# Transformer layer: two gated FFNs around latent attention and window pooling

A Trainium2 kernel in Tile, and a series of changes to it. Each change is traced through the code, then its result is given.

The kernel runs one layer over 272 tokens: a gated feed-forward block, a mixer that joins latent attention over 16 heads with windowed mean pooling, and a second feed-forward block, all kept in SBUF. Each product with a weight matrix is split into float32r high and low parts, and `W.take` hands out weight tiles that the sync queue loads and the scalar and vector engines divide ahead of use. Each weight tile taken calls `later.tick()`, and `later` issues deferred vector, scalar and GpSimd steps after a set number of such ticks, so that they fall between matmuls. Large buffers share nine slots of tag "S", matmul outputs share eight PSUM banks of tag "ps", and the attention loop reuses two-entry rings such as `p_r` and `pt_r`. Reads and writes of one buffer are synchronised in the order in which the code issues them, so a step deferred too long is ordered after the reader that needed it.

## The inputs

The reference program's inputs, by name, type and shape:

~~~text
x: float32 [1, 256, 2048]
meta_tokens: float32 [16, 2048]
norm_ffn1_pre: float32 [1, 2048]
norm_ffn1_post: float32 [1, 2048]
ffn1_w_gu: float32 [1, 2048, 11264]
ffn1_w_down: float32 [1, 5632, 2048]
norm_mix_pre: float32 [1, 2048]
norm_mix_post: float32 [1, 2048]
w_in: float32 [1, 2048, 6208]
pool_w: float32 [1, 4, 256, 256]
pool_scale: float32 [1, 1024]
w_pool_o: float32 [1, 1024, 2048]
q_a_norm: float32 [1, 512]
w_q_b: float32 [1, 512, 3072]
kv_a_norm: float32 [1, 512]
w_kv_b: float32 [1, 512, 4096]
w_mla_o: float32 [1, 2048, 2048]
w_out: float32 [1, 2048, 2048]
norm_ffn2_pre: float32 [1, 2048]
norm_ffn2_post: float32 [1, 2048]
ffn2_w_gu: float32 [1, 2048, 11264]
ffn2_w_down: float32 [1, 5632, 2048]
~~~

## The kernel

This version passes the check below.

~~~python
import math
from contextlib import ExitStack
import numpy as np
import concourse.bass as bass
import concourse.tile as tile
from concourse import mybir
F32 = mybir.dt.float32
F32R = mybir.dt.float32r
AF = mybir.ActivationFunctionType
ALU = mybir.AluOpType
P = 128
DM = 2048
NMETA = 16
L = 272
R = 256
KD = DM // P
DFF = 5632
KF = DFF // P
HEADS = 16
EPS = 1e-6
SCALE = 192.0 ** -0.5
WINDOWS = (2, 4, 8, 16)
CH, PT = 8, 4
RAW, HL = 5, 6
WARM = (3, 7)
GAP, SPACE = 4, 12
G_F1PRE, G_F1POST, G_MPRE, G_MPOST, G_F2PRE, G_F2POST = (16 * i for i in range(6))
G_PS, G_QA, G_KVA = 96, 104, 108
NG = 112
C_COS, C_SIN, C_MASK, C_KPE, C_FREE = 0, 272, 544, 960, 1232
SLOT = KD * L
class Nothing:
    def __getattr__(self, name):
        return self
    def __getitem__(self, key):
        return self
    def __call__(self, *args, **kwargs):
        return self
    def __enter__(self):
        return self
    def __exit__(self, *args):
        return False
class Weights:
    def __init__(self, nc, raw, parts, src, order, tick):
        self.nc, self.raw, self.parts, self.src, self.tick = nc, raw, parts, src, tick
        self.plan = order
        self.total = 0 if order is None else -(-len(order) // CH)
        self.order = []
        self.loaded, self.split = {}, {}
        self.n_loaded = self.n_split = 0
    def load(self, upto):
        while self.n_loaded < min(upto, self.total):
            c = self.n_loaded
            t = self.raw.tile([P, CH * P], F32, tag="raw", name=f"raw{c}")
            step = PT * P if c == 0 else CH * P
            for a in range(0, CH * P, step):
                self.nc.sync.dma_start(t[:, a : a + step], self.src[c, :, a : a + step])
            self.loaded[c] = t
            self.n_loaded += 1
    def divide(self, upto):
        nc = self.nc
        n = PT * P
        while self.n_split < min(upto, self.total * CH // PT):
            p = self.n_split
            c, half = divmod(p, CH // PT)
            t = self.loaded[c][:, half * n : (half + 1) * n]
            hi = self.parts.tile([P, n], F32R, tag="hi", name=f"hi{p}")
            lo = self.parts.tile([P, n], F32R, tag="lo", name=f"lo{p}")
            nc.scalar.activation(hi, t, AF.Copy)
            nc.vector.tensor_tensor(lo, t, hi.bitcast(F32), op=ALU.subtract)
            self.split[p] = (hi, lo)
            self.n_split += 1
    def take(self, *tiles):
        n = len(tiles)
        room = PT - len(self.order) % PT
        if room < n:
            self.order += [None] * room
        at = len(self.order)
        self.order += tiles
        if self.plan is None:
            return Nothing(), Nothing()
        assert self.plan[at : at + n] == list(tiles)
        p, j = divmod(at, PT)
        self.load((p + HL - 1) * PT // CH + RAW)
        self.divide(p + min(HL - 1, p // 2 + 2))
        for _ in tiles:
            self.tick()
        hi, lo = self.split[p]
        s = slice(j * P, (j + n) * P)
        return hi[:, s], lo[:, s]
class Later:
    def __init__(self):
        self.now, self.due = 0, []
    def __call__(self, *steps):
        at = self.now
        for delay, run in steps:
            at += delay
            self.due.append((at, run))
        self.due.sort(key=lambda d: d[0])
    def tick(self):
        self.now += 1
        while self.due and self.due[0][0] <= self.now:
            self.due.pop(0)[1]()
    def flush(self):
        while self.due:
            self.due.pop(0)[1]()
def build(nc, tc, ctx, hT, wsrc, gains_d, const_d, tables_d, out, order):
    mm = nc.tensor.matmul
    act = nc.scalar.activation
    dve = nc.vector
    pool_e = nc.gpsimd
    keep = ctx.enter_context(tc.tile_pool(name="keep", bufs=1))
    raw = ctx.enter_context(tc.tile_pool(name="raw", bufs=RAW))
    parts = ctx.enter_context(tc.tile_pool(name="parts", bufs=HL))
    big = ctx.enter_context(tc.tile_pool(name="big", bufs=9))
    tmp = ctx.enter_context(tc.tile_pool(name="tmp", bufs=6))
    psum = ctx.enter_context(tc.tile_pool(name="psum", bufs=8, space=bass.MemoryType.PSUM))
    later = Later()
    W = Weights(nc, raw, parts, wsrc, order, later.tick)
    def slot(cols, dt, name):
        t = big.tile([P, SLOT], dt, tag="S", name=name)
        return t[:, :cols]
    def slot3(n, m, dt, name):
        return slot(n * m, dt, name).rearrange("p (a b) -> p a b", a=n)
    def bank(name):
        return psum.tile([P, 512], F32, tag="ps", name=name)
    def temp(name):
        return tmp.tile([P, L], F32, tag="tmp", name=name)
    h = slot3(KD, L, F32, "h")
    gains = keep.tile([P, NG], F32, tag="gains", name="gains")
    const = keep.tile([P, 2 * P], F32, tag="const", name="const")
    nc.scalar.dma_start(gains, gains_d)
    zero = temp("zero")
    dve.memset(zero, 0.0)
    act(zero[:, P : P + 1], zero[:, :1], AF.Copy)
    for a, n, c in ((0, 1, 1), (1, 1, 2), (2, 2, 4), (4, 2, RAW)):
        nc.sync.dma_start(h[:, a : a + n, :], hT[:, a : a + n, :])
        W.load(c)
    pool_e.dma_start(const, const_d)
    ident, ones = const[:, :P], const[:, P:]
    eps = keep.tile([P, 2], F32, tag="eps", name="eps")
    pool_e.memset(eps[:, 0:1], EPS)
    pool_e.memset(eps[:, 1:2], 4 * EPS)
    acc = keep.tile([P, L], F32, tag="acc", name="acc")
    rs = keep.tile([P, L], F32, tag="rs", name="rs")
    small = keep.tile([P, 16], F32, tag="small", name="small")
    def gain(col, k):
        return gains[:, col + k : col + k + 1]
    class Two:
        def __init__(self, n, T, name, src=None):
            self.T, self.at = T, 16 * T
            self.s = [src or slot(self.at, F32R, f"{name}{i}") for i in range(-(-n // 8))]
            self.s = [a[:, : self.at].rearrange("p (a b c) -> p a b c", a=8, b=2) for a in self.s]
        def hi(self, k, t=None):
            return self.s[k // 8][:, k % 8, 0, self.T - (t or self.T) :]
        def lo(self, k, t=None):
            return self.s[k // 8][:, k % 8, 1, self.T - (t or self.T) :]
        def both(self, k, t):
            return self.s[k // 8][:, k % 8, :, self.T - t :]
    def mm3(o, w, x, first, last):
        (wh, wl), (xh, xl) = w, x
        mm(o, wh, xh, start=first, stop=False)
        mm(o, wh, xl, start=False, stop=False)
        mm(o, wl, xh, start=False, stop=last)
    def mm_wide(b, w, x, k, first, last):
        mm(b.rearrange("p (b c) -> p b c", b=2), w[0], x.both(k, R), start=first, stop=last,
           skip_group_check=True)
        mm(b[:, :R], w[1], x.hi(k, R), start=False, stop=last, skip_group_check=True)
    def join(b, s):
        act(s, b[:, R:], AF.Copy)
        return GAP, lambda: dve.tensor_tensor(s, b[:, :R], s, op=ALU.add)
    def warm(n, x=ident):
        b = bank("warm")
        for _ in range(n):
            mm(b[:, :P], x[:, :P], x[:, :P], start=True, stop=True)
    def rms_sums(sources, T, n, half=False):
        b = bank("rms")
        tt = (0, P, L - P)[: 3 if T == L else 2]
        m, c0 = len(tt), 400
        for i, s in enumerate(sources):
            for j, t0 in enumerate(tt):
                mm(b[:, c0 + j : c0 + j + 1], s[:, t0 : t0 + P], ones[:, :1],
                   start=i == 0 and j == 0, stop=i == len(sources) - 1, skip_group_check=True)
        sd = tmp.tile([P, 4], F32, tag="sd", name="sd", bufs=2)
        f = 4 if half else 1
        act(sd[:, :m], b[:, c0 : c0 + m], AF.Sqrt, scale=f / n, bias=eps[:, f // 4 : f // 4 + 1])
        dve.reciprocal(sd[:, :m], sd[:, :m])
        return b, sd
    def rms_spread(b, sd, T):
        for j, (t0, c) in enumerate(((0, 0), (P, 0), (L - P, P - NMETA))[: 3 if T == L else 2]):
            mm(b[:, t0 + c : t0 + P], sd[:, j : j + 1].to_broadcast([P, P]), ident[:, c:],
               start=True, stop=True)
    def rms(sources, T, n, half=False, wait=(0, 0)):
        b, sd = rms_sums(sources, T, n, half)
        warm(wait[0])
        rms_spread(b, sd, T)
        warm(wait[1])
        return b
    def squares(src, T, j, last=False):
        if j == 0:
            act(acc[:, :T], src, AF.Square)
            return []
        s = temp("sq")
        act(s[:, :T], src, AF.Square)
        if last:
            return [s]
        pool_e.tensor_tensor(acc[:, :T], acc[:, :T], s[:, :T], op=ALU.add)
        return []
    def load_table(func=AF.Sqrt):
        act(small[:, 15:16], eps[:, 0:1], func)
    class Stream:
        def __init__(self, T, g, update):
            self.T, self.g, self.update = T, g, update
            self.x = Two(KD, T, "x")
            self.last = []
        def step(self, s):
            k, T = s + 1, self.T
            todo = self.update(k + 1) if k + 1 < KD else ()
            if 0 <= k < KD:
                src, g, hi = h[:, k, L - T :], gain(self.g, k), self.x.hi(k)
                act(hi, src, AF.Copy, scale=g)
            for f in todo:
                f()
            if 0 <= k < KD:
                dve.scalar_tensor_tensor(self.x.lo(k), src, g, hi.bitcast(F32),
                                         op0=ALU.mult, op1=ALU.subtract)
                self.last = squares(src, T, k, k == KD - 1)
        def scale(self):
            b, sd = rms_sums([acc] + self.last, self.T, DM)
            def spread():
                rms_spread(b, sd, self.T)
                dve.tensor_copy(rs[:, : self.T], b[:, : self.T])
            return spread
    def products(names, n_k, x, T, wave, evac, stream=None, hooks={}, narrow=()):
        wide = [T == R and i not in narrow for i in range(len(names))]
        def part(i, k, b):
            t = T[i] if isinstance(T, list) else T
            w = W.take((names[i][0], k, names[i][1]))
            if wide[i]:
                mm_wide(b, w, x, k, k == 0, k == n_k - 1)
            else:
                mm3(b[:, :t], w, (x.hi(k, t), x.lo(k, t)), k == 0, k == n_k - 1)
        banks = [bank(f"w{i}") for i in range(wave)]
        if stream:
            stream.step(-2)
            stream.step(-1)
            W.divide(1)
        for k in range(n_k if wave else 0):
            if stream:
                stream.step(k)
                if k == n_k - 1:
                    spread = stream.scale()
            if k in hooks:
                hooks[k]()
            for i in range(wave):
                part(i, k, banks[i])
        if stream:
            spread()
        for i in range(wave):
            later((1 + SPACE * i, lambda i=i: evac(i, banks[i], wide[i])))
        for i in range(wave, len(names)):
            b = bank("m")
            for k in range(n_k):
                part(i, k, b)
            evac(i, b, wide[i])
    def post(names, n_k, x, T, g_post, half, wave, wait):
        t = slot3(KD, T, F32, "t")
        last = []
        def evac(j, b, wide):
            def rest():
                last.extend(squares(s, T, j, j == KD - 1))
                act(t[:, j, :], s, AF.Copy, scale=gain(g_post, j))
            if wide:
                s = temp("sum")[:, :R]
                later(join(b, s), (GAP, rest))
            else:
                s = b[:, :T]
                rest()
        products(names, n_k, x, T, wave, evac, narrow=(KD - 1,))
        later.flush()
        return t, rms([acc] + last, T, DM, half, wait)
    def advance(t, b, T, g_pre):
        def update(k):
            hk = h[:, k, L - T :]
            e = pool_e if k > 1 else dve
            return (lambda: dve.tensor_tensor(t[:, k, :], t[:, k, :], b[:, :T], op=ALU.mult),
                    lambda: e.tensor_tensor(hk, hk, t[:, k, :], op=ALU.add))
        return Stream(T, g_pre, update)
    def ffn(x, w_gu, w_down, g_post, wait):
        T = x.T
        a = Two(KF, T, "a")
        names = [(w_gu, j // 2 + (KF if j % 2 else 0)) for j in range(2 * KF)]
        gate = {}
        def evac(i, b, wide):
            j = i // 2
            u = temp("gu")[:, :T]
            scale = lambda src: dve.tensor_tensor(u, src, rs[:, :T], op=ALU.mult)
            if wide:
                first = (join(b, u), (0, lambda: scale(u)))
            else:
                scale(b[:, :T])
                first = ()
            if i % 2 == 0:
                gate[j] = u
                later(*first, (GAP, lambda: act(u, u, AF.Silu)))
                return
            hi, lo = a.hi(j), a.lo(j)
            later(*first, (GAP, lambda: dve.tensor_tensor(u, u, gate.pop(j), op=ALU.mult)),
                  (GAP, lambda: act(hi, u, AF.Copy)),
                  (GAP, lambda: dve.tensor_tensor(lo, u, hi.bitcast(F32), op=ALU.subtract)))
        products(names, KD, x.x, T, 6, evac, x)
        later.flush()
        load_table()
        return post([(w_down, j) for j in range(KD)], KF, a, T, g_post, True, 0, wait)
    warm(14, zero)
    def arrive(k):
        if k % 2 or not 2 <= k <= 10:
            return ()
        return (lambda: pool_e.dma_start(h[:, k + 4 : k + 6, :], hT[:, k + 4 : k + 6, :]),)
    t, b = ffn(Stream(L, G_F1PRE, arrive), "ffn1_w_gu", "ffn1_w_down", G_F1POST, WARM)
    x = advance(t, b, L, G_MPRE)
    MA = slot(SLOT, F32, "MA")
    pool_e.dma_start(MA[:, :C_KPE], tables_d)
    cos, sin, mask = MA[:, C_COS:C_SIN], MA[:, C_SIN:C_MASK], MA[:, C_MASK:C_KPE]
    kpe = MA[:, C_KPE:C_FREE]
    ckv = MA[:, C_FREE : C_FREE + 4 * L].rearrange("p (a b) -> p a b", a=4)
    cq = MA[:, C_FREE + 4 * L : C_FREE + 4 * L + 4 * R].rearrange("p (a b) -> p a b", a=4)
    kr = MA[:, C_FREE + 4 * L + 4 * R : C_FREE + 5 * L + 4 * R]
    CB = slot(8 * L + 8 * R, F32R, "CB")
    ckvh, ckvl = (CB[:, i * 4 * L : (i + 1) * 4 * L] for i in range(2))
    cq2 = CB[:, 8 * L : 8 * L + 8 * R].rearrange("p (a b c) -> p a b c", a=4, b=2)
    U = slot(10 * L, F32, "U")
    u = U[:, : 8 * L].rearrange("p (a b) -> p a b", a=8)
    win = [U[:, (8 + i) * L : (9 + i) * L] for i in range(2)]
    D = Two(8, R, "D")
    def rotate(o, src, s, T, lo):
        c = slice(L - T, L)
        r = temp("rot")
        def cross(q):
            a, z = 32 * q, 32 * (q ^ 1)
            dve.tensor_tensor(r[a : a + 32, :T], src[z : z + 32, :T], sin[z : z + 32, c], op=ALU.mult)
        later(*[(1, lambda q=q: cross(q)) for q in range(4)],
              (1, lambda: dve.tensor_tensor(o, src[:, :T], cos[:, c], op=ALU.mult)),
              (1, lambda: dve.tensor_tensor(o, o, r[:, :T], op=ALU.add)))
    def norm_small(src, T, g, hi, lo):
        st, last = {}, []
        def sums():
            st["b"], st["sd"] = rms_sums([acc] + last, T, 512)
        def scale(j):
            dve.tensor_tensor(src[:, j, :], src[:, j, :], st["b"][:, :T], op=ALU.mult)
        def high(j):
            act(hi(j), src[:, j, :], AF.Copy, scale=gain(g, j))
        def low(j):
            dve.scalar_tensor_tensor(lo(j), src[:, j, :], gain(g, j), hi(j).bitcast(F32),
                                     op0=ALU.mult, op1=ALU.subtract)
        later(*[(2 if j else 0, lambda j=j: last.extend(squares(src[:, j, :], T, j, j == 3))) for j in range(4)])
        later((14, sums), (6, lambda: rms_spread(st["b"], st["sd"], T)), (3, lambda: scale(0)))
        for j in range(4):
            if j:
                later((23 + j, lambda j=j: scale(j)))
            later((27 + 3 * j, lambda j=j: high(j)), (4, lambda j=j: low(j)))
    def windows(j):
        w = WINDOWS[j // 2]
        s = u[:, j, :]
        n, i = 1, 0
        while n < w:
            o = win[i]
            pool_e.tensor_tensor(o[:, 2 * n - 1 : L], s[:, 2 * n - 1 : L], s[:, n - 1 : L - n], op=ALU.add)
            s, n, i = o, 2 * n, 1 - i
        d = temp("d")
        def mean():
            dve.scalar_tensor_tensor(d[:, :R], s[:, NMETA:], 1.0 / w, u[:, j, NMETA:],
                                     op0=ALU.mult, op1=ALU.subtract)
        def high():
            act(D.hi(j), d[:, :R], AF.Copy)
        def low():
            dve.tensor_tensor(D.lo(j), d[:, :R], D.hi(j).bitcast(F32), op=ALU.subtract)
        later((9, mean), (2, high), (2, low))
    names = [("w_in", ("kv", j)) for j in range(4)] + [("w_in", ("kr", 0))]
    names += [("w_in", ("q", j)) for j in range(4)] + [("w_in", ("u", j)) for j in range(8)]
    width = [L] * 5 + [R] * 4 + [L] * 8
    def evac_in(i, b, wide):
        T = width[i]
        to = ([ckv[:, j, :] for j in range(4)] + [kr] + [cq[:, j, :] for j in range(4)]
              + [u[:, j, :] for j in range(8)])[i]
        dve.tensor_tensor(to, b[:, :T], rs[:, L - T :], op=ALU.mult)
        if i == 5:
            rotate(kpe, kr, 0, L, 0)
        if i == 10:
            norm_small(ckv, L, G_KVA, lambda j: ckvh[:, j * L : (j + 1) * L],
                       lambda j: ckvl[:, j * L : (j + 1) * L])
        if i == 12:
            norm_small(cq, R, G_QA, lambda j: cq2[:, j, 0, :], lambda j: cq2[:, j, 1, :])
        if i >= 9:
            windows(i - 9)
    products(names, KD, x.x, width, 6, evac_in, x)
    zp = slot3(KD, R, F32, "zp")
    zm = slot3(KD, R, F32, "zm")
    names = [("w_in", ("gp" if i < KD else "gm", i % KD)) for i in range(2 * KD)]
    Y = {}
    def evac_gate(i, b, wide):
        z = (zp if i < KD else zm)[:, i % KD, :]
        later(join(b, z), (0, lambda: dve.tensor_tensor(z, z, rs[:, NMETA:], op=ALU.mult)),
              (GAP, lambda: act(z, z, AF.Sigmoid)))
        if i == 8:
            Y["all"] = slot(SLOT, F32R, "Y")
            Y["y"] = Two(8, R, "y", Y["all"])
        if 8 <= i < 16:
            g, m = divmod(i - 8, 2)
            c = bank("pool")
            for k in range(2):
                mm3(c[:, :R], W.take(("pool_w", (g, k), m)), (D.hi(2 * g + k), D.lo(2 * g + k)), k == 0, k == 1)
            j, s = i - 8, gain(G_PS, i - 8)
            hi, lo = Y["y"].hi(j), Y["y"].lo(j)
            act(hi, c[:, :R], AF.Copy, scale=s)
            later((2, lambda: dve.scalar_tensor_tensor(lo, c[:, :R], s, hi.bitcast(F32),
                                                       op0=ALU.mult, op1=ALU.subtract)))
        if i == 17:
            rest = Y["all"][:, 16 * R :]
            pool_e.memset(rest.bitcast(F32), 0.0)
            for part, e in ((0, pool_e), (1, dve)):
                src = CB[:, 4 * L * part : 4 * L * (part + 1)].rearrange("p (a b) -> p a b", a=4)
                dst = rest[:, 64 + 16 * part : 64 + 16 * part + P].rearrange("p (a b) -> p a b", a=4)
                later((4, lambda e=e, dst=dst, src=src: e.tensor_copy(
                    dst[:, :, :NMETA], src[:, :, L - NMETA :].bitcast(F32))))
    products(names, KD, x.x, R, 0, evac_gate)
    later.flush()
    load_table(AF.Exp)
    yp, tail = Y["y"], Y["all"][:, 16 * R :]
    o2 = Two(HEADS, R, "o")
    QK = slot(SLOT, F32, "QK")
    at = [0]
    def ring(n, cols):
        r = []
        for _ in range(n):
            r.append(QK[:, at[0] : at[0] + cols])
            at[0] += cols
        assert at[0] <= SLOT
        return r
    q_r, k_r, qp_r, p_r, pt_r = ring(2, R), ring(2, L), ring(2, R), ring(2, 432), ring(2, 640)
    for pt in pt_r:
        pool_e.memset(pt[:, :P], 0.0)
    v_r = [MA[:, C_FREE + i * 1536 : C_FREE + (i + 1) * 1536].rearrange("p (a b) -> p a b", a=3)
           for i in range(2)]
    def proj_q(i):
        b = bank("q")
        for k in range(4):
            mm3(b[:, :R], W.take(("w_q_b", k, ("n", i))), (cq2[:, k, 0, :], cq2[:, k, 1, :]), k == 0, k == 3)
        act(q_r[i % 2], b[:, :R], AF.Copy)
    def proj_k(i):
        b = bank("k")
        for k in range(4):
            s = slice(k * L, (k + 1) * L)
            mm3(b[:, :L], W.take(("w_kv_b", k, ("k", i))), (ckvh[:, s], ckvl[:, s]), k == 0, k == 3)
        act(k_r[i % 2], b[:, :L], AF.Copy)
    def proj_qr(i):
        b = bank("qr")
        for k in range(4):
            mm3(b[:, :R], W.take(("w_q_b", k, ("r", i))), (cq2[:, k, 0, :], cq2[:, k, 1, :]), k == 0, k == 3)
        rotate(qp_r[i % 2], b, 0, R, 0)
    def proj_v(g):
        bs = [bank(f"v{i}") for i in range(3)]
        for k in range(4):
            wh, wl = W.take(*[("w_kv_b", k, ("v", 4 * g + j)) for j in range(4)])
            for part in range(2):
                h_, l_ = (CB[:, o : o + P] for o in (i * 4 * L + k * L + part * P for i in range(2)))
                mm(bs[part], h_, wh, start=k == 0, stop=False)
                mm(bs[part], h_, wl, start=False, stop=False)
                mm(bs[part], l_, wh, start=False, stop=k == 3)
            c = tail[:, 32 * k : 32 * k + P]
            mm(bs[2], c, wh, start=k == 0, stop=False)
            mm(bs[2], c, wl, start=False, stop=k == 3)
        for part in range(3):
            act(v_r[g % 2][:, part, :], bs[part], AF.Copy)
    def scores(i):
        b = bank("s")
        hp = 64 * (i % 2)
        q, k, qp = q_r[i % 2], k_r[i % 2], qp_r[(i // 2) % 2]
        for c, t0, n in ((0, 0, 144), (144, P, L)):
            mm(b[:, c : c + n], q[:, t0 : t0 + P], k[:, :n], start=True, stop=False)
            mm(b[:, c : c + n], qp[hp : hp + 64, t0 : t0 + P], kpe[hp : hp + 64, :n], start=False, stop=True)
        p = p_r[i % 2]
        st = tmp.tile([P, 6], F32, tag="st", name="st", bufs=2)
        blocks = list(enumerate(((0, 144), (144, L))))
        def greatest():
            for j, (c, n) in blocks:
                dve.tensor_tensor_reduce(p[:, c : c + n], b[:, c : c + n], mask[:, c : c + n], scale=1.0,
                                         scalar=-3.0e38, op0=ALU.add, op1=ALU.max, accum_out=st[:, j : j + 1])
            dve.tensor_scalar_mul(st[:, 2:4], st[:, 0:2], -SCALE)
        def exponents():
            for j, (c, n) in blocks:
                act(p[:, c : c + n], p[:, c : c + n], AF.Exp, scale=SCALE, bias=st[:, 2 + j : 3 + j],
                    accum_out=st[:, 4 + j : 5 + j])
        def shares():
            dve.reciprocal(st[:, 4:6], st[:, 4:6])
            dve.tensor_scalar_mul(p[:, 416:], p[:, 400:416], st[:, 5:6])
            for j, (c, n) in blocks:
                dve.tensor_scalar_mul(p[:, c : c + n], p[:, c : c + n], st[:, 4 + j : 5 + j])
        later((2, greatest), (3, exponents), (2, shares))
    def turn(i):
        b = bank("pt")
        p = p_r[i % 2]
        for c, a, n in ((P, 272, P), (2 * P, 0, P), (3 * P, 144, P), (0, 336, 96), (0, P, NMETA)):
            nc.tensor.transpose(b[:n, c : c + P], p[:, a : a + n], ident)
        pt = pt_r[i % 2]
        act(pt[:, P : 4 * P], b[:, P:], AF.Copy)
        dve.tensor_copy(pt[:NMETA, :P], b[:NMETA, :P])
        dve.tensor_copy(pt[64:96, 4 * P :], b[64:96, :P])
    def values(i):
        b = bank("o")
        v, pt = v_r[(i // 4) % 2], pt_r[i % 2]
        c = slice((i % 4) * P, (i % 4 + 1) * P)
        mm(b[:, :R], v[:, 0, c], pt[:, R : 2 * R], start=True, stop=False, skip_group_check=True)
        mm(b[:, :R], v[:, 1, c], pt[:, :R], start=False, stop=False, skip_group_check=True)
        mm(b[:, P:R], v[64:96, 2, c], pt[64:96, 4 * P :], start=False, stop=True, skip_group_check=True)
        hi, lo = o2.hi(i), o2.lo(i)
        act(hi, b[:, :R], AF.Copy)
        later((2, lambda: dve.tensor_tensor(lo, b[:, :R], hi.bitcast(F32), op=ALU.subtract)))
    def pool_out(m, ks, b):
        for k in ks:
            mm3(b[:, :R], W.take(("w_pool_o", k, m)), (yp.hi(k), yp.lo(k)), k == 0, k == 7)
        if ks[-1] == 7:
            dve.tensor_tensor(zp[:, m, :], b[:, :R], zp[:, m, :], op=ALU.mult)
    proj_qr(0)
    proj_q(0)
    proj_k(0)
    proj_v(0)
    for i in range(HEADS):
        scores(i)
        g = i // 4 + 1
        if i + 1 < HEADS:
            proj_q(i + 1)
            proj_k(i + 1)
        if i % 2 == 0 and i + 2 < HEADS:
            proj_qr(i // 2 + 1)
        if i % 4 == 1 and g < 4:
            proj_v(g)
        b = bank("po")
        pool_out(i, range(4), b)
        if i + 1 < HEADS:
            turn(i)
        pool_out(i, range(4, 8), b)
        if i + 1 < HEADS:
            values(i)
    y = Two(KD, R, "y")
    def evac_mla(m, b, wide):
        z, s = zm[:, m, :], temp("sum")[:, :R]
        def gated():
            dve.tensor_tensor(z, s, z, op=ALU.mult)
            pool_e.tensor_tensor(z, z, zp[:, m, :], op=ALU.add)
        later(join(b, s), (0, gated), (GAP + 3, lambda: act(y.hi(m), z, AF.Copy)),
              (GAP, lambda: dve.tensor_tensor(y.lo(m), z, y.hi(m).bitcast(F32), op=ALU.subtract)))
    last = HEADS - 1
    products([("w_mla_o", m) for m in range(KD)], HEADS, o2, R, 2, evac_mla,
             hooks={3: lambda: turn(last), 8: lambda: values(last)})
    later.flush()
    load_table()
    t, b = post([("w_out", m) for m in range(KD)], KD, y, R, G_MPOST, False, 6, WARM)
    t, b = ffn(advance(t, b, R, G_F2PRE), "ffn2_w_gu", "ffn2_w_down", G_F2POST, (0, 0))
    for a, n, e in ((0, 1, dve), (1, 1, dve), (3, 1, pool_e), (2, 1, dve), (4, 2, dve), (8, 1, pool_e), (6, 2, dve),
                    (9, 2, dve), (11, 1, pool_e), (12, 2, dve), (15, 1, pool_e), (14, 1, dve)):
        o, f = t[:, a : a + n, :], (b if e is dve else rs)[:, :R]
        if n > 1:
            f = f[:, None, :].to_broadcast([P, n, R])
        else:
            f = f[:, None, :]
        e.tensor_tensor(o, o, f, op=ALU.mult)
        e.tensor_tensor(o, o, h[:, a : a + n, NMETA:], op=ALU.add)
        nc.sync.dma_start(out[:, a : a + n, :], o)
        if a == 0:
            act(rs[:, :R], b[:, :R], AF.Copy)
    return W.order
def columns(name, m):
    a = np.arange(P)
    if name == "w_in":
        kind, j = m
        if kind == "kr":
            return 2048 + a % 64
        return {"u": 0, "q": 1024, "kv": 1536, "gp": 2112, "gm": 4160}[kind] + j * P + a
    if name == "w_q_b":
        kind, i = m
        if kind == "n":
            return i * 192 + a
        return (2 * i + a // 64) * 192 + P + a % 64
    if name == "w_kv_b":
        kind, i = m
        return i * 256 + (P if kind == "v" else 0) + a
    return m * P + a
def constants():
    f = np.float32
    pos = np.arange(L, dtype=f)
    inv = (f(10000.0) ** (-np.arange(0, 64, 2, dtype=f) / f(64))).astype(f)
    ang = (pos[:, None] * inv[None, :]).astype(f)
    cos, sin = np.cos(ang).T.astype(f), np.sin(ang).T.astype(f)
    mask = np.zeros((P, 416), f)
    q = np.arange(P)[:, None]
    mask[:, :144][np.arange(144)[None, :] > q + 16] = -1e30
    mask[:, 144:][np.arange(L)[None, :] > q + 144] = -1e30
    tables = np.concatenate([np.tile(cos, (4, 1)), np.tile(np.concatenate([sin, -sin]), (2, 1)), mask], 1)
    const = np.concatenate([np.eye(P, dtype=f), np.ones((P, P), f)], 1)
    return const, np.ascontiguousarray(tables)
def kernel(**inputs):
    import concourse.bacc as bacc
    from concourse.bass_utils import run_bass_kernel_spmd
    a = {k: np.asarray(v) for k, v in inputs.items()}
    dry = ExitStack()
    none = Nothing()
    order = build(none, none, dry, none, none, none, none, none, none, None)
    n = -(-len(order) // CH)
    w = np.zeros((n, P, CH, P), np.float32)
    for i, key in enumerate(order):
        if key is None:
            continue
        name, k, m = key
        src = a[name][0]
        if name == "pool_w":
            g, k = k
            src = src[g]
        c = columns(name, m)
        rows = src[k * P : (k + 1) * P]
        w[i // CH, :, i % CH, :] = rows[:, c[0] : c[0] + P] if c[-1] - c[0] == P - 1 and c[64] == c[0] + 64 else rows[:, c]
    hT = np.concatenate([a["meta_tokens"], a["x"][0]], 0).T.reshape(KD, P, L).transpose(1, 0, 2)
    gains = [a[k][0].reshape(-1, P).T for k in (
        "norm_ffn1_pre", "norm_ffn1_post", "norm_mix_pre", "norm_mix_post", "norm_ffn2_pre",
        "norm_ffn2_post", "pool_scale", "q_a_norm", "kv_a_norm")]
    const, tables = constants()
    arrays = {
        "hT": np.ascontiguousarray(hT), "w": w.reshape(n, P, CH * P),
        "gains": np.ascontiguousarray(np.concatenate(gains, 1)), "const": const, "tables": tables,
    }
    nc = bacc.Bacc("TRN2", target_bir_lowering=False, num_devices=1)
    args = [nc.dram_tensor(k, v.shape, F32, kind="ExternalInput").ap() for k, v in arrays.items()]
    out = nc.dram_tensor("out", (P, KD, R), F32, kind="ExternalOutput").ap()
    with tile.TileContext(nc) as tc, tc.manual_schedule(), ExitStack() as ctx:
        build(nc, tc, ctx, *args, out, order)
    r = run_bass_kernel_spmd(nc, [arrays], core_ids=[0])
    got = r.results[0]["out"]
    return np.ascontiguousarray(got.transpose(2, 1, 0)).reshape(1, R, DM)
~~~

## The check

Each version is built for the chip and then run in the instruction-level simulator with its race detector on. The run must end, and the outputs must be finite and agree with the reference within bounds. A version can fail by a data race (a PSUM bank conflict among them), a semaphore race, a deadlock, NaN or inf, wrong values, a read of memory that it has not written, or a refusal by the build. The simulator fills memory that was never written with NaN and refuses most reads of bytes that still belong to an earlier tile. Tile gives a tile its slot at its first write; tiles of one tag take their slots in the order in which the code first writes them, while other ready work may be reordered; a deadlock over slots is found when the kernel is built.

## Change 1, to the kernel above

~~~diff
--- before.py
+++ after.py
@@ -527,21 +527,20 @@
     proj_v(0)
     for i in range(HEADS):
         scores(i)
-        g = i // 4 + 1
+        if i:
+            values(i - 1)
         if i + 1 < HEADS:
             proj_q(i + 1)
             proj_k(i + 1)
         if i % 2 == 0 and i + 2 < HEADS:
             proj_qr(i // 2 + 1)
-        if i % 4 == 1 and g < 4:
-            proj_v(g)
+        if i and i % 4 == 0:
+            proj_v(i // 4)
         b = bank("po")
-        pool_out(i, range(4), b)
+        pool_out(i, range(6), b)
         if i + 1 < HEADS:
             turn(i)
-        pool_out(i, range(4, 8), b)
-        if i + 1 < HEADS:
-            values(i)
+        pool_out(i, range(6, 8), b)
     y = Two(KD, R, "y")
     def evac_mla(m, b, wide):
         z, s = zm[:, m, :], temp("sum")[:, :R]
~~~

The change runs `values(i - 1)` right after `scores(i)`, calls `proj_v(i // 4)` at the first head of each later group, and splits `pool_out` six and two around `turn(i)`. Two things are to be checked: whether `v_r` holds the right group's values at each `values` call, and whether `pt_r[i % 2]` keeps head i's transposed shares until `values(i)` has read them.

`proj_v(0)` fills `v_r[0]` before the loop. At i = 4 the code issues `values(3)`, which reads `v_r[0]`, and then `proj_v(1)`, which writes `v_r[1]`; its first reader is `values(4)` at i = 5. At i = 8 `values(7)` reads `v_r[1]`, and `proj_v(2)` then writes `v_r[0]`, last read by `values(3)` four iterations before. At i = 12 `proj_v(3)` writes `v_r[1]` for heads 12 to 15. Each `values` call therefore finds its own group.

`turn(i)` issues its three copies into `pt_r[i % 2]` on the spot. `values(i)` follows `scores(i + 1)`; `turn(i + 1)` writes the other entry, and `turn(i + 2)` comes one iteration after `values(i)`. The shares it transposes are due 2 + 3 + 2 = 7 ticks after `scores(i)`, and at least 4 + 4 + 6 = 14 takes precede `turn(i)`. Head 15 has eight `pool_out` takes before `turn(last)` at hook 3, and `values(last)` is hook 8. The shares stay in place until they are read.

Verdict: it passes the check.

Result: the version passed the check.

## Change 2, to the kernel above

~~~diff
--- before.py
+++ after.py
@@ -133,10 +133,9 @@
     zero = temp("zero")
     dve.memset(zero, 0.0)
     act(zero[:, P : P + 1], zero[:, :1], AF.Copy)
-    for a, n, c in ((0, 1, 1), (1, 1, 2), (2, 2, 4), (4, 2, RAW)):
+    for a, n, c in ((0, 1, 1), (1, 1, 2), (2, 2, 4), (4, 4, RAW)):
         nc.sync.dma_start(h[:, a : a + n, :], hT[:, a : a + n, :])
         W.load(c)
-    pool_e.dma_start(const, const_d)
     ident, ones = const[:, :P], const[:, P:]
     eps = keep.tile([P, 2], F32, tag="eps", name="eps")
     pool_e.memset(eps[:, 0:1], EPS)
@@ -312,11 +311,12 @@
         later.flush()
         load_table()
         return post([(w_down, j) for j in range(KD)], KF, a, T, g_post, True, 0, wait)
-    warm(14, zero)
+    warm(10, zero)
     def arrive(k):
-        if k % 2 or not 2 <= k <= 10:
+        if k % 2 or not 4 <= k <= 10:
             return ()
-        return (lambda: pool_e.dma_start(h[:, k + 4 : k + 6, :], hT[:, k + 4 : k + 6, :]),)
+        return (lambda: nc.scalar.dma_start(const, const_d) if k == 4 else None,
+                lambda: pool_e.dma_start(h[:, k + 4 : k + 6, :], hT[:, k + 4 : k + 6, :]),)
     t, b = ffn(Stream(L, G_F1PRE, arrive), "ffn1_w_gu", "ffn1_w_down", G_F1POST, WARM)
     x = advance(t, b, L, G_MPRE)
     MA = slot(SLOT, F32, "MA")
~~~

The change loads columns 4 to 7 of `h` in one sync transfer, moves the `const` load to the scalar queue inside `arrive`, and shortens the first `warm` to ten matmuls. Two things are to be checked: whether `const` is loaded before the first read of `ident` or `ones`, and whether the initial loop and `arrive` together load every column of `h` before `Stream.step` reads it.

`Stream.step(s)` sets `k = s + 1` and calls `self.update(k + 1)`, so `arrive(4)` runs in `step(2)`, and its first lambda issues the one `const` load there. Before it, `warm(10, zero)` multiplies `zero`, and the default `x=ident` is only a view. `ones` is first read by `rms_sums`, which `stream.scale()` calls when `k == n_k - 1`, at 15; `ident` is first read by `rms_spread`, called through `spread()` after the loop. Both reads are issued thirteen steps or more after the load and depend on it.

The initial loop now has the pairs (0, 1), (1, 1), (2, 2) and (4, 4), which cover columns 0 to 7. `arrive` passes its test for 4, 6, 8 and 10 and loads `h[:, k + 4 : k + 6, :]`, that is 8 to 15. Column j is read in `step(j - 1)`: columns 8 and 9 are requested in `step(2)` and first read in `step(7)`, and 14 and 15 are requested in `step(8)` and first read in `step(13)`. All sixteen columns are loaded once, before their readers.

Verdict: it passes the check.

Result: the version passed the check.

## Change 3, on top of change 1

~~~diff
--- before.py
+++ after.py
@@ -537,10 +537,10 @@
         if i and i % 4 == 0:
             proj_v(i // 4)
         b = bank("po")
-        pool_out(i, range(6), b)
+        pool_out(i, range(7), b)
         if i + 1 < HEADS:
             turn(i)
-        pool_out(i, range(6, 8), b)
+        pool_out(i, range(7, 8), b)
     y = Two(KD, R, "y")
     def evac_mla(m, b, wide):
         z, s = zm[:, m, :], temp("sum")[:, :R]
~~~

The change moves one more product of `pool_out` ahead of `turn(i)`, so seven precede it and one follows. Two things are to be checked: whether the `po` bank still receives one complete accumulation over eight products before `zp` is multiplied, and whether every write that `turn(i)` makes to `pt_r[i % 2]` precedes `values(i)` with only one `W.take` left before the next head.

`pool_out` passes `k == 0` as `first` and `k == 7` as `last` to `mm3`, and both calls use the same `b = bank("po")`. `range(7)` gives k = 0 to 6 with one start at k = 0; `range(7, 8)` gives k = 7 with the stop. The transposes of `turn(i)` between them write `bank("pt")`, a second tile. The Trainium skill's "PSUM — Partial Sum Buffer" says a first matmul clears written bits only in its own bank, so the `po` sum survives. `ks[-1] == 7` holds only in the second call, so `zp` is multiplied once, after all eight products.

`turn(i)` issues `act(pt[:, P : 4 * P], b[:, P:], AF.Copy)` and two `dve.tensor_copy` calls directly, with no `later`. They need no tick, so the single take that follows is enough: `scores(i + 1)` and then `values(i)` come after them in the code, and `values(i)` depends on them. Ahead of `turn(i)` in the loop stand at least 4 + 4 + 7 = 15 takes, and `shares` is due at 7. Both places hold.

Verdict: it passes the check.

Result: the version passed the check.

## Change 4, on top of change 2

~~~diff
--- before.py
+++ after.py
@@ -394,7 +394,9 @@
         if i >= 9:
             windows(i - 9)
     products(names, KD, x.x, width, 6, evac_in, x)
-    zp = slot3(KD, R, F32, "zp")
+    zp_rest = slot(SLOT, F32, "zp")
+    zp = zp_rest[:, : KD * R].rearrange("p (a b) -> p a b", a=KD)
+    zp_rest = zp_rest[:, KD * R :]
     zm = slot3(KD, R, F32, "zm")
     names = [("w_in", ("gp" if i < KD else "gm", i % KD)) for i in range(2 * KD)]
     Y = {}
@@ -428,20 +430,22 @@
     load_table(AF.Exp)
     yp, tail = Y["y"], Y["all"][:, 16 * R :]
     o2 = Two(HEADS, R, "o")
-    QK = slot(SLOT, F32, "QK")
-    at = [0]
+    VP = slot(4096, F32R, "VP")
+    v_h, v_l = (VP[:, i * 1024 : (i + 1) * 1024].rearrange("p (a b) -> p a b", a=2) for i in range(2))
+    pt_r = [VP[:, 2048 + i * 1024 : 2048 + (i + 1) * 1024].rearrange("p (a b) -> p a b", a=2) for i in range(2)]
+    for pt in pt_r:
+        pool_e.memset(pt[:, :, :P].bitcast(F32), 0.0)
+    rest_r = [zp_rest[:, i * P : (i + 1) * P] for i in range(2)]
+    at = [C_FREE]
     def ring(n, cols):
         r = []
         for _ in range(n):
-            r.append(QK[:, at[0] : at[0] + cols])
+            r.append(MA[:, at[0] : at[0] + cols])
             at[0] += cols
         assert at[0] <= SLOT
         return r
-    q_r, k_r, qp_r, p_r, pt_r = ring(2, R), ring(2, L), ring(2, R), ring(2, 432), ring(2, 640)
-    for pt in pt_r:
-        pool_e.memset(pt[:, :P], 0.0)
-    v_r = [MA[:, C_FREE + i * 1536 : C_FREE + (i + 1) * 1536].rearrange("p (a b) -> p a b", a=3)
-           for i in range(2)]
+    q_r, k_r, qp_r, p_r = ring(2, R), ring(2, L), ring(2, R), ring(2, 432)
+    v_rest = ring(1, 512)[0]
     def proj_q(i):
         b = bank("q")
         for k in range(4):
@@ -470,8 +474,12 @@
             c = tail[:, 32 * k : 32 * k + P]
             mm(bs[2], c, wh, start=k == 0, stop=False)
             mm(bs[2], c, wl, start=False, stop=k == 3)
-        for part in range(3):
-            act(v_r[g % 2][:, part, :], bs[part], AF.Copy)
+        for part in range(2):
+            act(v_h[:, part, :], bs[part], AF.Copy)
+        act(v_rest, bs[2], AF.Copy)
+        for part in range(2):
+            later((1, lambda part=part: dve.tensor_tensor(
+                v_l[:, part, :], bs[part], v_h[:, part, :].bitcast(F32), op=ALU.subtract)))
     def scores(i):
         b = bank("s")
         hp = 64 * (i % 2)
@@ -503,16 +511,20 @@
         for c, a, n in ((P, 272, P), (2 * P, 0, P), (3 * P, 144, P), (0, 336, 96), (0, P, NMETA)):
             nc.tensor.transpose(b[:n, c : c + P], p[:, a : a + n], ident)
         pt = pt_r[i % 2]
-        act(pt[:, P : 4 * P], b[:, P:], AF.Copy)
-        dve.tensor_copy(pt[:NMETA, :P], b[:NMETA, :P])
-        dve.tensor_copy(pt[64:96, 4 * P :], b[64:96, :P])
+        act(pt[:, 0, P:], b[:, P:], AF.Copy)
+        act(pt[:NMETA, 0, :P], b[:NMETA, :P], AF.Copy)
+        later((2, lambda: dve.tensor_tensor(pt[:, 1, P:], b[:, P:], pt[:, 0, P:].bitcast(F32), op=ALU.subtract)),
+              (0, lambda: dve.tensor_tensor(pt[:NMETA, 1, :P], b[:NMETA, :P], pt[:NMETA, 0, :P].bitcast(F32),
+                                            op=ALU.subtract)),
+              (0, lambda: dve.tensor_copy(rest_r[i % 2][64:96, :], b[64:96, :P])))
     def values(i):
         b = bank("o")
-        v, pt = v_r[(i // 4) % 2], pt_r[i % 2]
+        pt, rest = pt_r[i % 2], rest_r[i % 2]
         c = slice((i % 4) * P, (i % 4 + 1) * P)
-        mm(b[:, :R], v[:, 0, c], pt[:, R : 2 * R], start=True, stop=False, skip_group_check=True)
-        mm(b[:, :R], v[:, 1, c], pt[:, :R], start=False, stop=False, skip_group_check=True)
-        mm(b[:, P:R], v[64:96, 2, c], pt[64:96, 4 * P :], start=False, stop=True, skip_group_check=True)
+        for part, s in ((0, slice(R, 2 * R)), (1, slice(0, R))):
+            mm3(b[:, :R], (v_h[:, part, c], v_l[:, part, c]), (pt[:, 0, s], pt[:, 1, s]), part == 0, part == 1)
+            if part == 0:
+                mm(b[:, P:R], v_rest[64:96, c], rest[64:96, :], start=False, stop=False, skip_group_check=True)
         hi, lo = o2.hi(i), o2.lo(i)
         act(hi, b[:, :R], AF.Copy)
         later((2, lambda: dve.tensor_tensor(lo, b[:, :R], hi.bitcast(F32), op=ALU.subtract)))
~~~

The change splits values and transposed shares into float32r high and low parts, keeps one `v_h`, `v_l` and `v_rest`, and moves the rings `q_r`, `k_r`, `qp_r` and `p_r` into `MA`. Two things are to be checked: whether `v_h`, `v_l` and `v_rest` hold head i's group whenever `values(i)` runs, and whether the deferred writes of `pt[:, 1]` and `rest_r` are issued before `values(i)` reads them.

The loop of the version it starts from calls `proj_v(g)` under `if i % 4 == 1 and g < 4`, so `proj_v(1)` is issued at i = 1, ahead of `values(1)` at the end of that iteration. `v_r[g % 2]` kept two groups; now `proj_v` writes the only `v_h`, `v_l` and `v_rest`. At i = 1 it fills them with heads 4 to 7, the `v_l` part one tick later, during `pool_out(1, range(4), b)`. `values(1)` then reads columns 128 to 255, which hold head 5. Heads 1, 2 and 3 take the values of heads 5, 6 and 7; the calls at i = 5 and 9 do the same to heads 5 to 7 and 9 to 11.

`turn(i)` defers its writes of `pt[:, 1]` and `rest_r` by 2 ticks, and `pool_out(i, range(4, 8), b)` supplies 4 before `values(i)`, so the shares are complete.

Every access is ordered and every byte written, yet nine of sixteen heads multiply their shares by another head's values. The output is finite and wrong.

Verdict: it gives wrong values.

Result: the version gave wrong values.

~~~text
output 0 (1, 256, 2048): relative error 5.588e-01 (under 2e-2 is asked for); farthest at (0, 144, 1844): -3.7911126613616943 for 0.6830275058746338
~~~

## Change 5, on top of change 1

~~~diff
--- before.py
+++ after.py
@@ -129,7 +129,7 @@
     h = slot3(KD, L, F32, "h")
     gains = keep.tile([P, NG], F32, tag="gains", name="gains")
     const = keep.tile([P, 2 * P], F32, tag="const", name="const")
-    nc.scalar.dma_start(gains, gains_d)
+    nc.sync.dma_start(gains, gains_d)
     zero = temp("zero")
     dve.memset(zero, 0.0)
     act(zero[:, P : P + 1], zero[:, :1], AF.Copy)
@@ -333,15 +333,15 @@
     u = U[:, : 8 * L].rearrange("p (a b) -> p a b", a=8)
     win = [U[:, (8 + i) * L : (9 + i) * L] for i in range(2)]
     D = Two(8, R, "D")
-    def rotate(o, src, s, T, lo):
+    def rotate(o, src, T):
         c = slice(L - T, L)
         r = temp("rot")
         def cross(q):
             a, z = 32 * q, 32 * (q ^ 1)
-            dve.tensor_tensor(r[a : a + 32, :T], src[z : z + 32, :T], sin[z : z + 32, c], op=ALU.mult)
+            pool_e.tensor_tensor(r[a : a + 32, :T], src[z : z + 32, :T], sin[z : z + 32, c], op=ALU.mult)
         later(*[(1, lambda q=q: cross(q)) for q in range(4)],
-              (1, lambda: dve.tensor_tensor(o, src[:, :T], cos[:, c], op=ALU.mult)),
-              (1, lambda: dve.tensor_tensor(o, o, r[:, :T], op=ALU.add)))
+              (1, lambda: pool_e.tensor_tensor(o, src[:, :T], cos[:, c], op=ALU.mult)),
+              (1, lambda: pool_e.tensor_tensor(o, o, r[:, :T], op=ALU.add)))
     def norm_small(src, T, g, hi, lo):
         st, last = {}, []
         def sums():
@@ -385,7 +385,7 @@
               + [u[:, j, :] for j in range(8)])[i]
         dve.tensor_tensor(to, b[:, :T], rs[:, L - T :], op=ALU.mult)
         if i == 5:
-            rotate(kpe, kr, 0, L, 0)
+            rotate(kpe, kr, L)
         if i == 10:
             norm_small(ckv, L, G_KVA, lambda j: ckvh[:, j * L : (j + 1) * L],
                        lambda j: ckvl[:, j * L : (j + 1) * L])
@@ -394,7 +394,9 @@
         if i >= 9:
             windows(i - 9)
     products(names, KD, x.x, width, 6, evac_in, x)
-    zp = slot3(KD, R, F32, "zp")
+    zp_rest = slot(SLOT, F32, "zp")
+    zp = zp_rest[:, : KD * R].rearrange("p (a b) -> p a b", a=KD)
+    zp_rest = zp_rest[:, KD * R :]
     zm = slot3(KD, R, F32, "zm")
     names = [("w_in", ("gp" if i < KD else "gm", i % KD)) for i in range(2 * KD)]
     Y = {}
@@ -428,20 +430,22 @@
     load_table(AF.Exp)
     yp, tail = Y["y"], Y["all"][:, 16 * R :]
     o2 = Two(HEADS, R, "o")
-    QK = slot(SLOT, F32, "QK")
-    at = [0]
+    VP = slot(4096, F32R, "VP")
+    v_h, v_l = (VP[:, i * 1024 : (i + 1) * 1024].rearrange("p (a b) -> p a b", a=2) for i in range(2))
+    pt_r = [VP[:, 2048 + i * 1024 : 2048 + (i + 1) * 1024].rearrange("p (a b) -> p a b", a=2) for i in range(2)]
+    for pt in pt_r:
+        pool_e.memset(pt[:, :, :P].bitcast(F32), 0.0)
+    rest_r = [zp_rest[:, i * P : (i + 1) * P] for i in range(2)]
+    at = [C_FREE]
     def ring(n, cols):
         r = []
         for _ in range(n):
-            r.append(QK[:, at[0] : at[0] + cols])
+            r.append(MA[:, at[0] : at[0] + cols])
             at[0] += cols
         assert at[0] <= SLOT
         return r
-    q_r, k_r, qp_r, p_r, pt_r = ring(2, R), ring(2, L), ring(2, R), ring(2, 432), ring(2, 640)
-    for pt in pt_r:
-        pool_e.memset(pt[:, :P], 0.0)
-    v_r = [MA[:, C_FREE + i * 1536 : C_FREE + (i + 1) * 1536].rearrange("p (a b) -> p a b", a=3)
-           for i in range(2)]
+    q_r, k_r, qp_r, p_r = ring(2, R), ring(2, L), ring(2, R), ring(2, 432)
+    v_rest = ring(1, 512)[0]
     def proj_q(i):
         b = bank("q")
         for k in range(4):
@@ -457,7 +461,9 @@
         b = bank("qr")
         for k in range(4):
             mm3(b[:, :R], W.take(("w_q_b", k, ("r", i))), (cq2[:, k, 0, :], cq2[:, k, 1, :]), k == 0, k == 3)
-        rotate(qp_r[i % 2], b, 0, R, 0)
+        c = temp("qr")
+        act(c[:, :R], b[:, :R], AF.Copy)
+        rotate(qp_r[i % 2], c, R)
     def proj_v(g):
         bs = [bank(f"v{i}") for i in range(3)]
         for k in range(4):
@@ -470,8 +476,12 @@
             c = tail[:, 32 * k : 32 * k + P]
             mm(bs[2], c, wh, start=k == 0, stop=False)
             mm(bs[2], c, wl, start=False, stop=k == 3)
-        for part in range(3):
-            act(v_r[g % 2][:, part, :], bs[part], AF.Copy)
+        for part in range(2):
+            act(v_h[:, part, :], bs[part], AF.Copy)
+        act(v_rest, bs[2], AF.Copy)
+        for part in range(2):
+            later((1, lambda part=part: dve.tensor_tensor(
+                v_l[:, part, :], bs[part], v_h[:, part, :].bitcast(F32), op=ALU.subtract)))
     def scores(i):
         b = bank("s")
         hp = 64 * (i % 2)
@@ -503,16 +513,20 @@
         for c, a, n in ((P, 272, P), (2 * P, 0, P), (3 * P, 144, P), (0, 336, 96), (0, P, NMETA)):
             nc.tensor.transpose(b[:n, c : c + P], p[:, a : a + n], ident)
         pt = pt_r[i % 2]
-        act(pt[:, P : 4 * P], b[:, P:], AF.Copy)
-        dve.tensor_copy(pt[:NMETA, :P], b[:NMETA, :P])
-        dve.tensor_copy(pt[64:96, 4 * P :], b[64:96, :P])
+        act(pt[:, 0, P:], b[:, P:], AF.Copy)
+        act(pt[:NMETA, 0, :P], b[:NMETA, :P], AF.Copy)
+        later((2, lambda: dve.tensor_tensor(pt[:, 1, P:], b[:, P:], pt[:, 0, P:].bitcast(F32), op=ALU.subtract)),
+              (0, lambda: dve.tensor_tensor(pt[:NMETA, 1, :P], b[:NMETA, :P], pt[:NMETA, 0, :P].bitcast(F32),
+                                            op=ALU.subtract)),
+              (0, lambda: dve.tensor_copy(rest_r[i % 2][64:96, :], b[64:96, :P])))
     def values(i):
         b = bank("o")
-        v, pt = v_r[(i // 4) % 2], pt_r[i % 2]
+        pt, rest = pt_r[i % 2], rest_r[i % 2]
         c = slice((i % 4) * P, (i % 4 + 1) * P)
-        mm(b[:, :R], v[:, 0, c], pt[:, R : 2 * R], start=True, stop=False, skip_group_check=True)
-        mm(b[:, :R], v[:, 1, c], pt[:, :R], start=False, stop=False, skip_group_check=True)
-        mm(b[:, P:R], v[64:96, 2, c], pt[64:96, 4 * P :], start=False, stop=True, skip_group_check=True)
+        for part, s in ((0, slice(R, 2 * R)), (1, slice(0, R))):
+            mm3(b[:, :R], (v_h[:, part, c], v_l[:, part, c]), (pt[:, 0, s], pt[:, 1, s]), part == 0, part == 1)
+            if part == 0:
+                mm(b[:, P:R], v_rest[64:96, c], rest[64:96, :], start=False, stop=False, skip_group_check=True)
         hi, lo = o2.hi(i), o2.lo(i)
         act(hi, b[:, :R], AF.Copy)
         later((2, lambda: dve.tensor_tensor(lo, b[:, :R], hi.bitcast(F32), op=ALU.subtract)))
~~~

The change splits values and shares into float32r parts with a single `v_h`, `v_l` and `v_rest`, runs `rotate` on GpSimd from an SBUF copy, and relocates buffers. Two things are to be checked: whether the writes that `turn(i)` defers are issued before `values(i)` reads `pt` and `rest_r`, and whether `proj_v` rewrites `v_h`, `v_l` and `v_rest` only after the previous group's last `values`.

`turn(i)` defers the writes of `pt[:, 1, P:]`, `pt[:NMETA, 1, :P]` and `rest_r[i % 2]` to one point, 2 ticks on. `pool_out(i, range(6, 8), b)` takes two tiles, and `W.take` ticks before it returns, so the second take issues all three. `scores(i + 1)` and `values(i)` come after. For head 15, `turn(last)` at hook 3 is followed by five steps of two takes before `values(last)` at hook 8. Rows 16 and up of `pt[:, :, :P]` keep the zeros of the memset. Every operand is written before its read.

`proj_v(i // 4)` runs at i = 4, 8 and 12, and in each of these iterations `values(i - 1)` stands above it: `values(3)`, `values(7)` and `values(11)`, each the last reader of the old group. The `act` calls on `v_h` and `v_rest` follow those matmuls, and the `v_l` writes, due after 1 tick, are issued by the first take of `pool_out(i, range(6), b)`. The next reader, `values(i)`, is one iteration away, so one copy of each buffer suffices.

Verdict: it passes the check.

Result: the version passed the check.

## Change 6, on top of change 5

~~~diff
--- before.py
+++ after.py
@@ -133,10 +133,9 @@
     zero = temp("zero")
     dve.memset(zero, 0.0)
     act(zero[:, P : P + 1], zero[:, :1], AF.Copy)
-    for a, n, c in ((0, 1, 1), (1, 1, 2), (2, 2, 4), (4, 2, RAW)):
+    for a, n, c in ((0, 1, 1), (1, 1, 2), (2, 2, 4), (4, 4, RAW)):
         nc.sync.dma_start(h[:, a : a + n, :], hT[:, a : a + n, :])
         W.load(c)
-    pool_e.dma_start(const, const_d)
     ident, ones = const[:, :P], const[:, P:]
     eps = keep.tile([P, 2], F32, tag="eps", name="eps")
     pool_e.memset(eps[:, 0:1], EPS)
@@ -312,11 +311,12 @@
         later.flush()
         load_table()
         return post([(w_down, j) for j in range(KD)], KF, a, T, g_post, True, 0, wait)
-    warm(14, zero)
+    warm(10, zero)
     def arrive(k):
-        if k % 2 or not 2 <= k <= 10:
+        if k % 2 or not 4 <= k <= 10:
             return ()
-        return (lambda: pool_e.dma_start(h[:, k + 4 : k + 6, :], hT[:, k + 4 : k + 6, :]),)
+        return (lambda: nc.scalar.dma_start(const, const_d) if k == 4 else None,
+                lambda: pool_e.dma_start(h[:, k + 4 : k + 6, :], hT[:, k + 4 : k + 6, :]),)
     t, b = ffn(Stream(L, G_F1PRE, arrive), "ffn1_w_gu", "ffn1_w_down", G_F1POST, WARM)
     x = advance(t, b, L, G_MPRE)
     MA = slot(SLOT, F32, "MA")
@@ -333,7 +333,7 @@
     u = U[:, : 8 * L].rearrange("p (a b) -> p a b", a=8)
     win = [U[:, (8 + i) * L : (9 + i) * L] for i in range(2)]
     D = Two(8, R, "D")
-    def rotate(o, src, T):
+    def rotate(o, src, s, T, lo):
         c = slice(L - T, L)
         r = temp("rot")
         def cross(q):
@@ -385,7 +385,7 @@
               + [u[:, j, :] for j in range(8)])[i]
         dve.tensor_tensor(to, b[:, :T], rs[:, L - T :], op=ALU.mult)
         if i == 5:
-            rotate(kpe, kr, L)
+            rotate(kpe, kr, 0, L, 0)
         if i == 10:
             norm_small(ckv, L, G_KVA, lambda j: ckvh[:, j * L : (j + 1) * L],
                        lambda j: ckvl[:, j * L : (j + 1) * L])
@@ -463,7 +463,7 @@
             mm3(b[:, :R], W.take(("w_q_b", k, ("r", i))), (cq2[:, k, 0, :], cq2[:, k, 1, :]), k == 0, k == 3)
         c = temp("qr")
         act(c[:, :R], b[:, :R], AF.Copy)
-        rotate(qp_r[i % 2], c, R)
+        rotate(qp_r[i % 2], c, 0, R, 0)
     def proj_v(g):
         bs = [bank(f"v{i}") for i in range(3)]
         for k in range(4):
~~~

The change loads columns 4 to 7 of `h` in one sync transfer, issues the `const` load from `arrive`, shortens the first `warm`, and gives `rotate` two unused parameters. Two things are to be checked: whether every column of `h` is loaded before `Stream.step` reads it, and whether the `const` load precedes every read of `ident` and `ones`.

The initial loop ends with the pair (4, 4), so its four transfers bring columns 0 to 3 and then 4 to 7 of `h`. `arrive` returns nothing for 2 and acts for 4, 6, 8 and 10, loading `h[:, k + 4 : k + 6, :]`: 8-9, 10-11, 12-13 and 14-15. `Stream.step(s)` reads column s + 1 and calls `arrive(s + 2)`, so `arrive(m)` runs in `step(m - 2)` and its first column is read in `step(m + 3)`, five steps later. No column is missing, and each load is issued before its reader.

The `const` lambda issues a load only for `k == 4`, in `step(2)`. `warm(10, zero)` reads `zero` alone, and `products` multiplies weights by `x`. The first read of `ones` is in `rms_sums`, after `step(15)`; `ident` follows in `rms_spread`, and `warm(wait[0])` later in `rms`. One load thus precedes every read.

`rotate(o, src, s, T, lo)` is called as `rotate(kpe, kr, 0, L, 0)` and `rotate(qp_r[i % 2], c, 0, R, 0)`, so `T` still receives `L` and `R`.

Verdict: it passes the check.

Result: the version passed the check.
